# A change to a kernel

A Trainium2 kernel in Tile for eight cores. Each change is traced through the code before it is run; then its result is given, and at the end why.

## The inputs

From the reference program:

~~~python
D_MODEL = 1024
BATCH = 1
SEQ = 1024
DEPTH = 1
HEAD_DIM = 64
ROT_DIM = HEAD_DIM // 4
ROPE_THETA = 500000.0
NSA_HEADS = 8
NSA_KV_GROUPS = 2
NSA_HPG = NSA_HEADS // NSA_KV_GROUPS
CMP_BLOCK = 32
CMP_STRIDE = 16
CMP_HIDDEN = 256
SLC_BLOCK = 64
SLC_TOPK = 16
WINDOW = 512
NSA_QBLOCK = 64
FORCED_SCORE = 1e4
HGRN_HEADS = 4
HGRN_DK = 64
HGRN_DV = 64
HGRN_CHUNK = 64
MEM_HEADS = 4
MEM_TOKENS = 256
NSA_WIDTH = NSA_HEADS * HEAD_DIM
NSA_KV_WIDTH = NSA_KV_GROUPS * HEAD_DIM
HGRN_WIDTH = HGRN_HEADS * HGRN_DK
MEM_WIDTH = MEM_HEADS * HEAD_DIM
MIX_WIDTH = NSA_WIDTH + HGRN_WIDTH + MEM_WIDTH
IN_SIZES = (NSA_WIDTH, NSA_KV_WIDTH, NSA_KV_WIDTH, NSA_KV_WIDTH, NSA_KV_WIDTH, NSA_KV_WIDTH, NSA_KV_WIDTH,
            3 * NSA_HEADS, HGRN_WIDTH, HGRN_WIDTH, HGRN_WIDTH, HGRN_WIDTH, MEM_WIDTH)
IN_WIDTH = sum(IN_SIZES)
D_FF = 2816
EPS = 1e-6
MASK_VALUE = -1e30
kernel_name = "hybrid_nsa_hgrn2_memory_macaron"
~~~

The reference program's inputs, by name, type and shape, before any split over the cores:

~~~text
x: bfloat16 [1, 1024, 1024]
mem: bfloat16 [1, 256, 1024]
ffn1_norm: bfloat16 [1, 1024]
ffn1_w_gate: bfloat16 [1, 1024, 2816]
ffn1_w_up: bfloat16 [1, 1024, 2816]
ffn1_w_down: bfloat16 [1, 2816, 1024]
mix_norm: bfloat16 [1, 1024]
w_in: bfloat16 [1, 1024, 2584]
w_out: bfloat16 [1, 1024, 1024]
nsa_q_norm: bfloat16 [1, 64]
nsa_k_norm: bfloat16 [1, 64]
cmp_pos_k: bfloat16 [1, 32, 64]
cmp_w1_k: bfloat16 [1, 2048, 256]
cmp_w2_k: bfloat16 [1, 256, 64]
cmp_pos_v: bfloat16 [1, 32, 64]
cmp_w1_v: bfloat16 [1, 2048, 256]
cmp_w2_v: bfloat16 [1, 256, 64]
nsa_out_norm: bfloat16 [1, 512]
hgrn_lb_logits: bfloat16 [2, 256]
hgrn_out_norm: bfloat16 [1, 256]
mem_norm: bfloat16 [1, 1024]
mem_w_k: bfloat16 [1, 1024, 256]
mem_w_v: bfloat16 [1, 1024, 256]
mem_q_norm: bfloat16 [1, 64]
mem_k_norm: bfloat16 [1, 64]
mem_out_norm: bfloat16 [1, 256]
ffn2_norm: bfloat16 [1, 1024]
ffn2_w_gate: bfloat16 [1, 1024, 2816]
ffn2_w_up: bfloat16 [1, 1024, 2816]
ffn2_w_down: bfloat16 [1, 2816, 1024]
~~~

## The kernel

This version passes the check below. Parts that the changes do not touch are left out, as marked.

~~~python
from contextlib import ExitStack
import numpy as np
import ml_dtypes
import concourse.bass as bass
from concourse import mybir
F32 = mybir.dt.float32
F16 = mybir.dt.float16
BF16 = mybir.dt.bfloat16
U16 = mybir.dt.uint16
ACT = mybir.ActivationFunctionType
ALU = mybir.AluOpType
AX = mybir.AxisListType
D = 1024
FF = 2816
EPS = 1e-6
ASC = 1.0 / 64.0
BIG = 60000.0
NEG = -1e30
GROUPS = [list(range(8))]
C_K, C_V, PW1 = 0, 256, 516
# ... lines 21 to 25 left out
def _u16(a):
    a = np.ascontiguousarray(a)
    return a.view(np.uint16).reshape(a.shape[0], -1)
def _consts():
    i = np.arange(128)
    own = np.where(i[None, :] <= i[:, None], 0.0, NEG)
    far = np.where(i[None, :] > i[:, None], 0.0, NEG)
    masks = np.concatenate([np.eye(128), own, far, own.T, far.T], axis=1)
    masks = masks.astype(ml_dtypes.bfloat16)
    id16 = np.eye(128, dtype=np.float16)
    pos = np.arange(1024, dtype=np.float32)
    inv = (np.float32(500000.0) ** (-(np.arange(0, 16, 2, dtype=np.float32) / np.float32(16)))).astype(np.float32)
    ang = pos[:, None] * inv[None, :]
    c, sn = np.cos(ang), np.sin(ang)
    rope = np.concatenate([c, c, -sn, sn], axis=1).astype(np.float32)
    bm = np.zeros((8, 12 * 128), np.float16)
    for p in range(8):
        for r in range(8):
            if r >= p:
                bm[p, r * 128:(r + 1) * 128] = -BIG
        for j in range(4):
            if p - 4 + j < 0:
# ... lines 48 to 54 stand in the diff
            sv[p, :, r] = float(r < p)
            sv[p, :, 8 + r] = 1.0 - float(r < p)
    hm = np.zeros((4, 128, 128), np.uint16)
    s, t = np.meshgrid(i, i, indexing="ij")
    for li, L in enumerate([64, 32, 16]):
        hm[li] = (s // (2 * L) == t // (2 * L)) & ((s // L) % 2 == 0) & ((t // L) % 2 == 1)
    hm[3] = (s // 16 == t // 16) & (s <= t)
# ... lines 62 to 68 stand in the diff
    es = ExitStack()
    with es:
        _body(tc, nc, ins, outs, es)
def _body(tc, nc, ins, outs, es):
    pid = nc.partition_id()
    C = {k: nc.inline_tensor(v, name="c_" + k) for k, v in _consts().items()}
    cp = es.enter_context(tc.sbuf_pool(name="const", bufs=1))
    wp = es.enter_context(tc.sbuf_pool(name="wff", bufs=9))
    op = es.enter_context(tc.sbuf_pool(name="outer", bufs=1))
    a2 = es.enter_context(tc.sbuf_pool(name="act2", bufs=2))
    pb = es.enter_context(tc.psum_pool(name="pb", bufs=8))
    V, S, G, T = nc.vector, nc.scalar, nc.gpsimd, nc.tensor
    E_ = mybir.EngineType
    es.enter_context(tc.manual_schedule(engines={E_.PE, E_.Activation, E_.DVE, E_.Pool, E_.SP}))
    def bank(shape, dt=F32):
        return pb.tile(shape, dt, name="bank", tag="bank")
    es1 = ExitStack()
    ep = es1.enter_context(tc.sbuf_pool(name="early", bufs=1))
    fix = cp.tile([128, 1312], U16, name="fix")
    id16 = fix[:, 0:128].bitcast(F16)
    masks = fix[:, 128:768].bitcast(BF16)
    idb, m_own, m_far, m_ownT, m_farT = [masks[:, j * 128:(j + 1) * 128] for j in range(5)]
    hmk = fix[:, 768:1280].rearrange("p (a b) -> p a b", a=4)
    d16 = fix[:, 1280:1312].bitcast(F32).rearrange("p (h i) -> p h i", h=4)
# ... lines 93 to 104 stand in the diff
    nc.scalar.dma_start(out=vecs[0:8, :], in_=ins["ffn1_norm"][0].rearrange("(a b) -> a b", b=128))
    nc.scalar.dma_start(out=fix[:], in_=C["fix"][:, :])
    load_x(0, 1)
    load_x(1, 1)
    load_x(2, 1)
    load_x(3, 1)
    wg = ep.tile([128, 8, FS], BF16, name="wg")
    nc.sync.dma_start(out=wg[:], in_=ins["ffn1_w_gate"][0].rearrange("(k p) f -> p k f", p=128))
    wu = ep.tile([128, 8, FS], BF16, name="wu")
    nc.sync.dma_start(out=wu[:], in_=ins["ffn1_w_up"][0].rearrange("(k p) f -> p k f", p=128))
    load_x(4, 2)
    load_x(6, 2)
    wd = ep.tile([128, 3, D], BF16, name="wd")
    nc.sync.dma_start(out=wd[:, 0:2, :], in_=ins["ffn1_w_down"][0][0:256, :].rearrange("(k p) d -> p k d", p=128))
    nc.sync.dma_start(out=wd[0:96, 2, :], in_=ins["ffn1_w_down"][0][256:352, :])
    for j, nm in enumerate(["mix_norm", "ffn2_norm", "mem_norm"]):
        nc.gpsimd.dma_start(out=vecs[8 * j + 8:8 * j + 16, :], in_=ins[nm][0].rearrange("(a b) -> a b", b=128))
    for r0, n, nm in [(32, 4, "nsa_out_norm"), (36, 2, "hgrn_out_norm"), (38, 2, "mem_out_norm")]:
        nc.gpsimd.dma_start(out=vecs[r0:r0 + n, :], in_=ins[nm][0].rearrange("(a b) -> a b", b=128))
    nc.gpsimd.dma_start(out=vecs[40:44, :], in_=ins["hgrn_lb_logits"][:, :].rearrange("l (a b) -> (l a) b", b=128))
    for j, nm in enumerate(["nsa_q_norm", "nsa_k_norm", "mem_q_norm", "mem_k_norm"]):
        nc.gpsimd.dma_start(out=hgain[:, j, :], in_=ins[nm][0:1, :].broadcast_to([128, 64]))
    S.preload_act_table_set("natural_log_exp_and_others")
    epsb = cp.tile([128, 1], F32, name="epsb")
# ... lines 129 to 136 stand in the diff
        S.activation(dst, ss, ACT.Ln, bias=epsb[:dst.shape[0], 0:1], scale=1.0 / n)
        S.activation(dst, dst, ACT.Exp, scale=-0.5)
    def sumsq(dst, src, n):
# ... lines 140 to 146 stand in the diff
    ssx = [op.tile([128, 4], F32, name="ssx%d" % i) for i in range(2)]
    def x_stat(hf):
        for t in range(0, 4, 2):
            sumsq(ssx[hf][:, t:t + 1], xa[:, 4 * hf + t, :], D)
            sumsq_v(ssx[hf][:, t + 1:t + 2], xa[:, 4 * hf + t + 1, :], D)
            rstd_of(ssx[hf][:, t:t + 2], ssx[hf][:, t:t + 2], D)
        for t in range(4):
            V.tensor_scalar(dgx[:, 4 * hf + t, :], id16, ssx[hf][:, t:t + 1], None, ALU.mult)
    def x_T(hf):
        sl = slice(4 * hf, 4 * hf + 4)
        for k in range(8):
# ... lines 158 to 162 left out
            else:
                S.activation(hTa[:, k, sl, :], pt[:], ACT.Copy, scale=gains[:, k:k + 1])
    FT = [(0, 128), (128, 128), (256, 96)]
    aT1 = ep.tile([128, 3, 8, 128], F16, name="aT1")
    def up_mm(hf, fi):
        sl = slice(4 * hf, 4 * hf + 4)
        f0, fw = FT[fi]
        pg, pu = bank([128, 4, 128]), bank([128, 4, 128])
        for ps, tw in ((pg, wg), (pu, wu)):
# ... lines 172 to 174 left out
    def up_act(hf, fi, pg, pu):
        sl = slice(4 * hf, 4 * hf + 4)
        f0, fw = FT[fi]
# ... lines 178 to 198 left out
    nc.scalar.dma_start(out=ownt[:], in_=C["own"][bass.ds(pid * 128, 128), :])
    def chunk():
        return wp.tile([128, 8, 512], BF16, name="wchunk", tag="wchunk")
    def win_tile(c0, w):
        t = chunk()
        nc.sync.dma_start(out=t[:, :, :w], in_=ins["w_in"][0][:, c0:c0 + w].rearrange("(k p) f -> p k f", p=128))
        return t
    memc = chunk()[:].rearrange("p a b -> p (a b)")
    memx = memc[:, 0:2 * D].rearrange("p (k d) -> p k d", k=2)
    memh = memc[:, 2 * D:4 * D].bitcast(F16).rearrange("p (k t) -> p k t", k=8)
    nc.sync.dma_start(out=memx, in_=ins["mem"][0].rearrange("(k p) d -> p k d", p=128))
    w_mkv = chunk()
    w_mk, w_mv = w_mkv[:, :, 0:256], w_mkv[:, :, 256:512]
    nc.sync.dma_start(out=w_mk, in_=ins["mem_w_k"][0].rearrange("(k p) f -> p k f", p=128))
    nc.sync.dma_start(out=w_mv, in_=ins["mem_w_v"][0].rearrange("(k p) f -> p k f", p=128))
# ... lines 214 to 217 left out
    w1, w2, pos = {}, {}, {}
    for a in "kv":
        w1[a] = chunk()[:].rearrange("p a b -> p (a b)").rearrange("p (k f) -> p k f", f=256)
        nc.sync.dma_start(out=w1[a], in_=ins["cmp_w1_" + a][0].rearrange("(k p) f -> p k f", p=128))
        w2[a] = cp.tile([128, 2, 64], BF16, name="w2" + a)
        nc.sync.dma_start(out=w2[a][:], in_=ins["cmp_w2_" + a][0].rearrange("(k p) f -> p k f", p=128))
        pos[a] = cp.tile([16, 128], BF16, name="pos" + a)
# ... lines 225 to 231 stand in the diff
    for t in (ksa, kwa):
        G.memset(t[64:96].rearrange("p a b c -> p (a b c)"), 0.0)
# ... lines 234 to 240 stand in the diff
        G.memset(t[96:97].rearrange("p a b -> p (a b)"), BIG)
    vm = op.tile([128, 2, 4, 65], F16, name="vm")
    G.memset(vm[:, :, :, 64:65], 1.0)
    def scaled_T(src, r, mul, gcol, dst, ks, evac=("V", "A")):
        dg = a2.tile([128, 128], F16, name="dg")
        V.tensor_scalar(dg[:], id16, r, mul, ALU.mult, ALU.mult)
        plain_T(src, dg[:], gcol, dst, ks, evac)
    def plain_T(src, dg, gcol, dst, ks, evac=("V", "A")):
        ks = list(ks)
        for i in range(0, len(ks), 4):
# ... lines 251 to 253 left out
            for j, k in enumerate(kk):
                T.matmul(pt[:, j, :], src[:, k * 128:(k + 1) * 128], dg, start=True, stop=True)
            if evac[(i // 4) % len(evac)] == "V":
                V.tensor_tensor(dst[:, kk[0]:kk[0] + n, :], pt[:, :n, :], gains[:, gcol + kk[0]:gcol + kk[0] + n].unsqueeze(2).to_broadcast([128, n, 128]), ALU.mult)
            else:
                for j, k in enumerate(kk):
                    S.activation(dst[:, k, :], pt[:, j, :], ACT.Copy, scale=gains[:, gcol + k:gcol + k + 1])
    def proj(wt, w, hT):
        ps = bank([128, 512])
        for k in range(8):
            T.matmul(ps[:, :w], hT[:, k, :], wt[:, k, :w], start=k == 0, stop=k == 7)
        return ps
# ... lines 266 to 272 left out
    def head_sq(srcs):
        sq = a2.tile([128, 8, 64], F32, name="sq")
# ... lines 275 to 288 left out
    def bch(r, n):
        return r.unsqueeze(2).to_broadcast([128, n, 64])
    def sigmoid(dst, src):
        S.activation(dst, src, ACT.Relu, bias=c80[:, 0:1])
        S.activation(dst, dst, ACT.Exp, bias=c80[:, 0:1], scale=-1.0)
        S.activation(dst, dst, ACT.Ln, bias=one1[:, 0:1])
        S.activation(dst, dst, ACT.Exp, scale=-1.0)
    def sig_steps(pairs):
        for i in range(4):
            for dst, src in pairs:
                if i == 0:
                    S.activation(dst, src, ACT.Relu, bias=c80[:, 0:1])
                elif i == 1:
                    S.activation(dst, dst, ACT.Exp, bias=c80[:, 0:1], scale=-1.0)
                elif i == 2:
                    S.activation(dst, dst, ACT.Ln, bias=one1[:, 0:1])
                else:
                    S.activation(dst, dst, ACT.Exp, scale=-1.0)
            yield
    x1 = op.tile([128, D], F32, name="x1")
    x1s = op.tile([128, D], F16, name="x1s")
    ss1 = op.tile([128, 4], F32, name="ss1")
# ... lines 311 to 322 left out
    def down(c0, w):
        pt = piece(part, c0, w)
        m = 512 // w
        for t in range(0, 8, m):
            po = bank([128, m, w])
# ... lines 328 to 361 left out
    def mem_post(t, pk):
        sq = head_sq([pk[:, 0]])
        S.copy(vm[:, t, :, 0:64], pk[:, 1])
        kmf = a2.tile([128, 4, 64], F32, name="kmf")
        V.tensor_tensor(kmf[:], pk[:, 0], hg(3, 4), ALU.mult)
        rm = head_fin(sq)
        kmn = a2.tile([128, 4, 64], F16, name="kmn")
        V.tensor_tensor(kmn[:], kmf[:], bch(rm, 4), ALU.mult)
        return kmn
    def mem_T(t, kmn):
        ptm = bank([64, 4, 128], F16)
        for h in range(4):
            T.transpose(ptm[:, h, :], kmn[:, h, :], id16)
        S.copy(kmT[:, :, t * 128:(t + 1) * 128], ptm[:])
    lbt = op.tile([128, 4], F32, name="lbt")
    V.tensor_tensor(lbt[:, 0:2], gains[:, 40:42], gains[:, 42:44], ALU.subtract)
    sigmoid(lbt[:, 0:2], lbt[:, 0:2])
    V.tensor_scalar(lbt[:, 2:4], lbt[:, 0:2], -1.0, 1.0, ALU.mult, ALU.add)
    ppos = bank([128, 2, 16])
    for ai, a in enumerate("kv"):
        T.matmul(ppos[:, ai, :], pos[a][:], idb[:16, :16], start=True, stop=True)
    posT = op.tile([128, 2, 16], F32, name="posT")
    S.copy(posT[:], ppos[:])
    pk0 = mem_mm(0)
    kmn0 = mem_post(0, pk0)
    x1_piece(0, *PIECES[0])
    pk1 = mem_mm(1)
# ... lines 389 to 395 stand in the diff
        rstd_of(r[:], r[:], d)
        return r
    hT = ap.tile([128, 8, 128], F16, name="hT", tag="hT")
    r1 = sum_rstd(ss1, 3, D)
    mem_T(0, kmn0)
    scaled_T(x1s, r1[:, 0:1], 1.0 / ASC, 8, hT, range(8))
    pay1r = ap.tile([128, PW1], U16, name="pay1")
    pay1 = pay1r[:].bitcast(F16)
    ev1r = ap.tile([128, 12, PW1], U16, name="every1")
    every1 = ev1r[:].bitcast(F16)
    vpay = pay1[:, C_V:C_V + 260].rearrange("p (j d) -> p j d", d=65)
    G.memset(vpay[:, :, 64:65], 1.0)
    G.memset(ev1r[:, 0:4, :], 0)
    ps_kv = proj(w_kv, 512, hT)
# ... lines 410 to 412 left out
    sqk = a2.tile([128, 8, 64], F32, name="sq")
    S.activation(sqk[:, 0:2, :], kv3[:, 4:6, :], ACT.Square)
    V.tensor_tensor(kn[:, :, 0, :], kv3[:, 4:6, :], hg(1, 2), ALU.mult)
    ps_kw = proj(w_kw, 280, hT)
# ... lines 417 to 464 left out
    gates = ap.tile([128, 8, 3], F32, name="gates")
    gf = gates[:].rearrange("p h c -> p (h c)")
# ... lines 467 to 482 left out
    V.tensor_tensor(qr[:], qn[:], bch(rq, 8), ALU.mult)
    ptq = bank([64, 8, 128], F16)
    for h in range(8):
        T.transpose(ptq[:, h, :], qr[:, h, :], id16)
    ps_ig = proj(w_ig, 512, hT)
    mxs = ap.tile([128, 8, 3], F32, name="mxs")
    mxw = ap.tile([128, 8, 2], F32, name="mxw")
    facs = ap.tile([128, 3, 8], F32, name="facs")
    ob = ap.tile([128, 8, 64], F32, name="ob")
    mixh = ap.tile([128, D], F16, name="mixh")
# ... lines 493 to 495 left out
    def bc4(m):
        return m.unsqueeze(1).to_broadcast([128, 4, 128])
    def masked4(mask, lhs, rhs):
        ps = bank([128, 4, 128])
        T.matmul(ps[:], idb, bc4(mask), start=True, stop=True)
        for j in range(4):
            T.matmul(ps[:, j, :], lhs(j), rhs(j), start=False, stop=True, skip_group_check=True)
        return ps
    def mx_own(g):
        ps = masked4(m_own, lambda j: qA[:, g * 4 + j, :], lambda j: ksa[:, g, 0, :])
        V.tensor_reduce(mxs[:, g * 4:g * 4 + 4, 0], ps[:], AX.X, ALU.max)
# ... lines 507 to 514 stand in the diff
    def mx_win(g, j):
        h = g * 4 + j
        ps = bank([128, 4, 128])
        T.matmul(ps[:], qA[:, h, :], kwa[:, g, 0:4, :], start=True, stop=True)
        T.matmul(ps[:, 0, :], idb, m_own, start=False, stop=True, skip_group_check=True)
        V.tensor_reduce(mxw[:, h, 1:2], ps[:].rearrange("p a b -> p (a b)"), AX.X, ALU.max)
    def mx_fin(g, br):
        qt, mx = ((qS, mxs), (qW, mxw))[br]
        nm = a2.tile([128, 4], F32, name="nm")
        V.tensor_reduce(nm[:], mx[:, g * 4:g * 4 + 4, :], AX.X, ALU.max, negate=True)
        nmz = a2.tile([128, 4, 4], F16, name="nmz")
        V.tensor_tensor(nmz[:], nm[:].unsqueeze(2).to_broadcast([128, 4, 4]), d16, ALU.mult)
        return qt, nmz
    def mx_fin2(g, f):
        qt, nmz = f
        pn = bank([128, 4, 128])
        for h in range(4):
            T.matmul(pn[64:68, h, :], nmz[:, h, :], id16, start=True, stop=True)
        S.copy(qt[64:68, g * 4:g * 4 + 4, :], pn[64:68])
    def vsl(g, j):
        if j == 0:
            return vpay[:, g, :]
        return every1[:, 3 + j, C_V + g * 65:C_V + g * 65 + 65]
    def vwn(g, j):
        if j == 0:
            return vpay[:, 2 + g, :]
        return vwin[:, j if j < 4 else 0, g, :]
    def p_score(g, br, j):
        qt, kt = ((qS, ksa), (qW, kwa))[br]
        ps = bank([128, 4, 128])
        mask = m_ownT if j == 0 else (m_farT if (br == 1 and j == 4) else None)
        if mask is not None:
            T.matmul(ps[:], idb, bc4(mask), start=True, stop=False)
        T.matmul(ps[:], kt[:, g, j, :], qt[:, g * 4:g * 4 + 4, :], start=mask is None, stop=True)
        P = a2.tile([128, 4, 128], F16, name="P", bufs=4)
        S.activation(P[:], ps[:], ACT.Exp)
        return P
    def p_val(po, g, br, j, P):
# ... lines 553 to 573 stand in the diff
    vwin = ap.tile([128, 4, 2, 65], F16, name="vwin")
    def gather_w(g):
        G.tensor_copy(kwa[0:64, g, 1:4, :], wk[:, g, 1:4, :])
        G.tensor_copy(kwa[0:64, g, 4, :], wk[:, g, 0, :])
    fg = ap.tile([128, 2, 128], F32, name="fg")
    for p in range(2):
        V.tensor_scalar(fg[:, p, :], sgf[:, 2 + p, :], lbt[:, 2 + p:3 + p], lbt[:, p:p + 1], ALU.mult, ALU.add)
    lf = ap.tile([128, 2, 128], F32, name="lf")
    S.activation(lf[:], fg[:], ACT.Ln)
    S.copy(qA[0:64, 0:4, :], ptq[:, 0:4, :])
    kh = ap.tile([128, 2, 128], F32, name="kh")
    V.tensor_scalar(kh[:], fg[:], -1.0, 1.0, ALU.mult, ALU.add)
    V.tensor_copy(qA[0:64, 4:8, :], ptq[:, 4:8, :])
    gather_w(0)
    E = ap.tile([128, 7, 256], F32, name="E", tag="E")
    for p in range(2):
        V.tensor_tensor_scan(E[:, 5, p * 128:(p + 1) * 128], ones[:], lf[:, p, :], 0.0, ALU.mult, ALU.add)
    b = E[:, 5, :]
    bv = b.rearrange("p (n l) -> p n l", l=128)
    V.tensor_tensor(E[:, 6, :].rearrange("p (n l) -> p n l", l=128), bv[:, :, 127:128].to_broadcast([128, 2, 128]), bv, ALU.subtract)
    Ex = ap.tile([128, 2, 256], F32, name="Ex", tag="s2", bufs=6)
# ... lines 595 to 601 stand in the diff
    q2 = qh[:].rearrange("p a t -> p (a t)")
    k2 = kh[:].rearrange("p a t -> p (a t)")
    for li, L in enumerate([64, 32, 16]):
        bv = b.rearrange("p (n l) -> p n l", l=2 * L)
        G.tensor_tensor(E[:, li, :].rearrange("p (n l) -> p n l", l=2 * L), bv,
                        bv[:, :, L - 1:L].to_broadcast([128, 128 // L, 2 * L]), ALU.subtract)
    V.tensor_tensor(Z[:, 6, :], Ex[:, 1, :], k2, ALU.mult)
    mx_sel(0, 0, 0)
    pke = bank([128, 2, 128], BF16)
    for p in range(2):
        T.transpose(pke[:, p, :], Z[:, 6, p * 128:(p + 1) * 128], idb)
    keT = ap.tile([128, 2, 128], BF16, name="keT")
    S.copy(keT[:], pke[:])
    S.copy(pay2[:, C_T:C_T + 128], psT[:].rearrange("p a b c d -> p (a b c d)"))
    bv = b.rearrange("p (n l) -> p n l", l=16)
    V.scalar_tensor_tensor(qh[:], sgf[:, 0:2, :], 0.125, psqf[:, 0:2, :], ALU.mult, ALU.mult)
    V.tensor_tensor(E[:, 3, :].rearrange("p (n l) -> p n l", l=16), bv, bv[:, :, 7:8].to_broadcast([128, 16, 16]), ALU.subtract)
    V.tensor_scalar(E[:, 4, :], E[:, 3, :], -1.0, None, ALU.mult)
    mx_sel(0, 0, 1)
    mx_sel(0, 1, 0)
# ... lines 622 to 626 left out
    S.copy(stp[:, 128:130], Ex[:, 0, :].rearrange("p (a t) -> p a t", a=2)[:, :, 127])
    S.copy(stp[:, 0:128], pst[:].rearrange("p a b -> p (a b)"))
    ev2r = ap.tile([128, 8, PW2], U16, name="every2")
# ... lines 630 to 634 left out
    gh = ap.tile([128, 256], F32, name="gh")
    S.copy(gh[:], ps_ig[:, 256:512])
    sgg = ap.tile([128, 256], F32, name="sgg", tag="s2", bufs=6)
    gate = cp.tile([1, 8], U16, name="gate")
    nc.sync.dma_start(out=gate[:], in_=ev2r[0:1, 7, 0:8])
    w_o = []
    for c in range(2):
# ... lines 642 to 666 stand in the diff
        sq = head_sq([qm3])
        qmf = a2.tile([128, 4, 64], F32, name="kmf")
        V.tensor_tensor(qmf[:], qm3, hg(2, 4), ALU.mult)
        return sq, qmf
    def mem_q1b(f):
        sq, qmf = f
        return head_fin(sq), qmf
    def mem_q1c(f):
        rm, qmf = f
        qmn = ap.tile([128, 4, 64], F16, name="qmn")
        V.tensor_tensor(qmn[:], qmf[:], bch(rm, 4), ALU.mult)
        return qmn
    def mem_q2(qmn):
        ptm = bank([64, 4, 128], F16)
        for h in range(4):
            T.transpose(ptm[:, h, :], qmn[:, h, :], id16)
        qmT = ap.tile([64, 4, 128], F16, name="qmT")
        S.copy(qmT[:], ptm[:])
# ... lines 685 to 694 left out
    def mem_pT():
        pmT = ap.tile([128, 8, 128], F16, name="pmT", tag="pmT")
# ... lines 697 to 715 left out
    def hg_z():
        E03 = E[:, 0:3, :]
        V.scalar_tensor_tensor(E03, E03, -1.0, E03, ALU.mult, ALU.min)
        S.activation(E[:, 0:5, :], E[:, 0:5, :], ACT.Exp)
        for li, L in enumerate([64, 32, 16]):
            for half, src in ((0, k2), (1, q2)):
                vw = lambda a: a.rearrange("p (n h l) -> p n h l", h=2, l=L)[:, :, half, :]
                G.tensor_tensor(vw(Z[:, li, :]), vw(E[:, li, :]), vw(src), ALU.mult)
        G.tensor_tensor(Z[:, 3, :], E[:, 3, :], q2, ALU.mult)
        G.tensor_tensor(Z[:, 4, :], E[:, 4, :], k2, ALU.mult)
        G.tensor_tensor(Z[:, 5, :], Ex[:, 0, :], q2, ALU.mult)
    def hg_intra(hh):
        r = slice(hh * 64, hh * 64 + 64)
        pA = bank([128, 2, 128])
        T.matmul(pA[:].rearrange("a b c -> a (b c)"), id16, zer[:, 0:256], start=True, stop=True)
        for p in range(2):
            for li, L in enumerate([64, 32, 16]):
                for n in range(64 // L):
                    s0 = 2 * L * n
                    c = p * 128 + s0
                    T.matmul(pA[s0:s0 + L, p, s0 + L:s0 + 2 * L], Z[r, li, c:c + L], Z[r, li, c + L:c + 2 * L],
                             start=False, stop=True, skip_group_check=True)
        pD = bank([128, 2, 128])
        for p in range(2):
            c = slice(p * 128, p * 128 + 128)
            T.matmul(pD[:, p, :], Z[r, 4, c], Z[r, 3, c], start=True, stop=True)
        S.copy(ATv[:, :, hh, :], pA[:])
        V.copy_predicated(ATv[:, :, hh, :], hmk[:, 3:4, :].to_broadcast([128, 2, 128]), pD[:])
# ... lines 744 to 750 stand in the diff
        G.tensor_tensor(decm[:], decm[:], svt[:, 8:16].unsqueeze(2).to_broadcast([128, 8, 2]), ALU.add)
        G.memset(wsuf[:, 6, :], 1.0)
        for r in range(5, -1, -1):
            G.tensor_tensor(wsuf[:, r, :], wsuf[:, r + 1, :], decm[:, r + 1, :], ALU.mult)
        G.tensor_tensor(wsuf[:, 0:7, :], wsuf[:, 0:7, :], svt[:, 0:7].unsqueeze(2).to_broadcast([128, 7, 2]), ALU.mult)
# ... lines 756 to 764 stand in the diff
        for hd in range(4):
            T.matmul(poh[:, hd, :], AT[:, hd, :], vh[:, hd, :], start=True, stop=True)
        ohi = ap.tile([128, 4, 64], F32, name="ohi", tag="s2", bufs=6)
        pois = []
        for hh in range(2):
            poi = bank([128, 2, 64])
            r = slice(hh * 64, hh * 64 + 64)
            for p in range(2):
                T.matmul(poi[:, p, :], Z[r, 5, p * 128:(p + 1) * 128], stb[r, p, :], start=True, stop=True)
            pois.append(poi)
        for hh in range(2):
            S.copy(ohi[:].rearrange("t (p h) v -> t p h v", h=2)[:, :, hh, :], pois[hh][:])
        V.tensor_tensor(oh[:], poh[:], ohi[:], ALU.add)
        return head_sq([oh[:]])
    def hg_out2(sq):
        return head_fin(sq)
    def hg_out3(rh):
# ... lines 782 to 787 stand in the diff
        eT = ev2[:, :, C_T:C_T + 128].rearrange("p r (h b j n) -> p r h b j n", h=2, b=2, j=4)
        for ht in range(2):
            hv = hid[:, ht].rearrange("p j (r n) -> p j r n", n=8)
            ea = eT[:, :, ht, 0].rearrange("p r j n -> p j r n")
            eb = eT[:, :, ht, 1].rearrange("p r j n -> p j r n")
# ... lines 793 to 801 stand in the diff
        for j in range(4):
            a = "kv"[j // 2]
            for ht in range(2):
# ... lines 805 to 811 stand in the diff
        rstd_of(ssc[:], ssc[:], 64)
        return sqc, ssc
    def cmp_kv2(f):
        sqc, ssc = f
        kcn = ap.tile([64, 2, 64], F16, name="kcn")
        V.tensor_tensor(kcn[:], sqc[:], ssc[:].unsqueeze(2).to_broadcast([64, 2, 64]), ALU.mult)
        return kcn
    def cmp_kT(kcn):
        ptkc = bank([64, 2, 64], F16)
# ... lines 821 to 867 stand in the diff
        if todo:
            g, br, j = todo.pop(0)
            queue.append((g, br, j, p_score(g, br, j)))
        if len(queue) > 2 or not todo:
            pv_pop()
# ... lines 873 to 882 stand in the diff
    mx_sel(0, 2, 0)
    mem_T(1, kmn1)
    B("q3", mem_q1c, "q2")
    mx_sel(0, 2, 1)
    next(sg1)
    mx_sel(0, 3, 0)
# ... lines 889 to 895 stand in the diff
    mem_s(0, box["qmT"])
# ... lines 897 to 920 stand in the diff
    mx_fin2(0, box["f01"])
# ... lines 922 to 981 stand in the diff
        if todo or queue:
            P_()
        if fins:
            F_()
    rn = sum_rstd(ssn, 2, 512)
    po = [bank([128, 512]) for _ in range(2)]
    for c in range(2):
# ... lines 989 to 997 stand in the diff
            T.matmul(po[c][:], mT[:, k, :], w_o[c][:, k, :], start=False, stop=k == 3)
# ... lines 999 to 1010 stand in the diff
                for k in range(8):
                    T.matmul(ps[:, j, :], tw[:, k, j * 128:(j + 1) * 128], hT2[:, k, :], start=k == 0, stop=k == 7)
        sg = a2.tile([128, 4, 128], F32, name="sg")
        S.activation(sg[:, :n, :], pg[:, :n, :], ACT.Silu)
        V.scalar_tensor_tensor(aT2[:, ft:ft + n, :], sg[:, :n, :], ASC, pu[:, :n, :], ALU.mult, ALU.mult)
        ft += n
# ... lines 1017 to 1024 stand in the diff
            (recv,) = cc.sems
            inc = cc.remote_dma_broadcast_einops(ya, yb[:], remote_sem=recv, repeat="R p f -> S p R f")
            cc.wait_inc(recv, inc, acquire=[ya])
        ov = outs[0][0].rearrange("(r p) d -> p r d", p=128)
        nc.sync.dma_start(out=ov[:, 0:4, c0:c0 + w], in_=ya[:, 0:4, :])
        nc.scalar.dma_start(out=ov[:, 4:8, c0:c0 + w], in_=ya[:, 4:8, :])
~~~

## The check

Each version is built for the chip and then run in the instruction-level simulator with its race detector on. The run must end, and the outputs must be finite and agree with the reference within bounds. A version can fail by a data race, a semaphore race, a deadlock, NaN or inf, wrong values, a read of memory that it has not written, or a refusal by the build. The simulator fills memory that was never written with NaN and refuses most reads of bytes that still belong to an earlier tile. Tile gives a tile its slot at its first write; tiles of one tag take their slots in the order in which the code first writes them, while other ready work may be reordered; a deadlock over slots is found when the kernel is built. The race detector takes semaphore waits and drains, with what follows from them, as order. Queue order serves between TensorE's matmuls and transposes, except in the row-tile case below; on another engine it does not order a compute instruction's write after an earlier compute instruction's read, whatever the distance. It also counts as data races, when nothing orders them, two engines on one PSUM bank and 32-partition quadrant, reads included; two matmuls from different row tiles of one tiling mode into one bank and quadrant; and two Pool instructions in which different Q7 cores both read or both write the same 16 partitions, the cores being counted from each operand's start partition. A wait on an engine's compute instruction covers its earlier compute instructions. Most reads of SBUF or PSUM bytes last written under another tensor's name are refused, padding included.

## Change 1, to the kernel above

~~~diff
--- before.py
+++ after.py
@@ -48,7 +48,10 @@
                 bm[p, 1024 + j * 128:1024 + (j + 1) * 128] = -BIG
     n = np.arange(64)
     ok = (n[None, :] * 16 + 31 <= np.arange(1024)[:, None]) & (n[None, :] < 63)
-    cm = np.concatenate([np.where(ok, 0.0, NEG), ok * 1.0], axis=1).astype(ml_dtypes.bfloat16)
+    cm = np.where(ok, 0.0, NEG).astype(ml_dtypes.bfloat16)
+    cmT = np.zeros((8, 128, 128), ml_dtypes.bfloat16)
+    for p in range(8):
+        cmT[p, 0:64] = cm[p * 128:(p + 1) * 128].T
     sv = np.zeros((8, 128, 18), np.float32)
     for p in range(8):
         for r in range(8):
@@ -62,7 +65,7 @@
     d16 = np.broadcast_to(np.eye(4, dtype=np.float32).reshape(1, 16), (128, 16))
     hm = np.ascontiguousarray(hm.transpose(1, 0, 2)).reshape(128, 512)
     fix = np.concatenate([_u16(id16), _u16(masks), hm, _u16(d16)], axis=1)
-    own_t = np.concatenate([_u16(rope), _u16(cm), _u16(sv.reshape(1024, 18))], axis=1)
+    own_t = np.concatenate([_u16(rope), _u16(cm), _u16(cmT.reshape(1024, 128)), _u16(sv.reshape(1024, 18))], axis=1)
     return dict(fix=fix, own=own_t, bm=bm)
 def kernel(tc, ins, outs):
     nc = tc.nc
@@ -93,12 +96,13 @@
     vecs = cp.tile([44, 128], BF16, name="vecs")
     hgain = cp.tile([128, 4, 64], BF16, name="hgains")
     xa = ep.tile([128, 8, D], BF16, name="xa", tag="xa")
-    ownt = cp.tile([128, 64 + 128 + 36], U16, name="ownt")
+    ownt = cp.tile([128, 64 + 192 + 36], U16, name="ownt")
     rope = ownt[:, 0:64].bitcast(F32)
-    cmk = ownt[:, 64:192].bitcast(BF16)
-    svt = ownt[:, 192:228].bitcast(F32)
+    cmk = ownt[:, 64:128].bitcast(BF16)
+    cmkT = ownt[0:64, 128:256].bitcast(BF16)
+    svt = ownt[:, 256:292].bitcast(F32)
     xo = op.tile([128, D], BF16, name="xo")
-    ksa = op.tile([97, 2, 9, 128], F16, name="ksa")
+    ksa = op.tile([97, 2, 8, 128], F16, name="ksa", tag="ksa")
     kwa = op.tile([97, 2, 5, 128], F16, name="kwa")
     def load_x(i, n):
         nc.sync.dma_start(out=xa[:, i:i + n, :], in_=ins["x"][0][i * 128:(i + n) * 128, :].rearrange("(t p) d -> p t d", p=128))
@@ -129,8 +133,9 @@
     one1 = cp.tile([128, 1], F32, name="one1")
     c80 = cp.tile([128, 1], F32, name="c80")
     ones = cp.tile([128, 128], F32, name="ones")
-    zer = cp.tile([128, 512], F16, name="zer")
-    for t, v in ((epsb, EPS), (one1, 1.0), (c80, 80.0), (ones, 1.0), (zer, 0.0)):
+    zer = cp.tile([128, 260], F16, name="zer")
+    on4 = cp.tile([4, 64], F16, name="on4")
+    for t, v in ((epsb, EPS), (one1, 1.0), (c80, 80.0), (ones, 1.0), (zer, 0.0), (on4, 1.0)):
         V.memset(t[:], v)
     gains = cp.tile([128, 44], F32, name="gains")
     def rstd_of(dst, ss, n):
@@ -140,7 +145,7 @@
         junk = a2.tile([128, D], F16, name="junk", bufs=1)
         S.activation(junk[:, :n], src, ACT.Square, accum_out=dst)
     def sumsq_v(dst, src, n):
-        junk = a2.tile([128, D], BF16, name="junkv", bufs=1)
+        junk = a2.tile([128, D], BF16, name="junkv", tag="sq")
         V.tensor_tensor_reduce(out=junk[:, :n], in0=src, in1=src, scale=1.0, scalar=0.0, op0=ALU.mult, op1=ALU.add, accum_out=dst)
     hTa = ep.tile([128, 8, 8, 128], F16, name="hTa", tag="hTa")
     dgx = ep.tile([128, 8, 128], F16, name="dgx")
@@ -225,7 +230,7 @@
         nc.sync.dma_start(out=pos[a][:], in_=ins["cmp_pos_" + a][0].rearrange("(k l) d -> k (l d)", l=2))
     w_ig = win_tile(1816, 512)
     for g in range(2):
-        nc.sync.dma_start(out=ksa[96:97, g, 1:9, :], in_=C["bm"][bass.ds(pid, 1), 0:1024].rearrange("a (b c) -> a b c", c=128))
+        nc.sync.dma_start(out=ksa[96:97, g, 1:8, :], in_=C["bm"][bass.ds(pid, 1), 0:896].rearrange("a (b c) -> a b c", c=128))
         nc.sync.dma_start(out=kwa[96:97, g, 1:4, :], in_=C["bm"][bass.ds(pid, 1), 1152:1536].rearrange("a (b c) -> a b c", c=128))
         nc.sync.dma_start(out=kwa[96:97, g, 4:5, :], in_=C["bm"][bass.ds(pid, 1), 1024:1152].rearrange("a (b c) -> a b c", c=128))
     w_qm = win_tile(2328, 256)
@@ -234,7 +239,7 @@
         G.memset(t[64:68].rearrange("p a b c -> p (a b c)"), 1.0)
         G.memset(t[96:97, :, 0, :], 0.0)
     qA = op.tile([97, 8, 128], F16, name="qA")
-    qS = op.tile([97, 8, 128], F16, name="qS")
+    qS = op.tile([97, 8, 128], F16, name="qS", tag="qS")
     qW = op.tile([97, 8, 128], F16, name="qW")
     for t in (qA, qS, qW):
         G.memset(t[64:96].rearrange("p a b -> p (a b)"), 0.0)
@@ -389,7 +394,8 @@
     x1_piece(1, *PIECES[1])
     x1_piece(2, *PIECES[2])
     es1.close()
-    ap = es.enter_context(tc.sbuf_pool(name="act", bufs=1, reuse_waits="tile"))
+    es2 = ExitStack()
+    ap = es2.enter_context(tc.sbuf_pool(name="act", bufs=1, reuse_waits="tile"))
     def sum_rstd(ss, n, d):
         r = a2.tile([128, 1], F32, name="r1")
         V.tensor_reduce(r[:], ss[:, 0:n], AX.X, ALU.add)
@@ -507,8 +513,9 @@
     def mx_sel(g, j, c):
         h = g * 4 + j
         ps = bank([128, 512])
-        T.matmul(ps[:], qA[:, h, :], ksa[:, g, 1 + 4 * c:5 + 4 * c, :], start=True, stop=True)
-        V.tensor_reduce(mxs[:, h, 1 + c:2 + c], ps[:], AX.X, ALU.max)
+        n = (512, 384)[c]
+        T.matmul(ps[:, :n], qA[:, h, :], ksa[:, g, 1 + 4 * c:1 + 4 * c + n // 128, :], start=True, stop=True)
+        V.tensor_reduce(mxs[:, h, 1 + c:2 + c], ps[:, :n], AX.X, ALU.max)
     def mx_far(g):
         ps = masked4(m_far, lambda j: qA[:, g * 4 + j, :], lambda j: kwa[:, g, 4, :])
         V.tensor_reduce(mxw[:, g * 4:g * 4 + 4, 0], ps[:], AX.X, ALU.max)
@@ -553,21 +560,19 @@
         if j == 0:
             T.matmul(po[:].rearrange("p a b -> p (a b)"), id16, zer[:, 0:260], start=True, stop=True, skip_group_check=True)
         vf = (vsl, vwn)[br]
-        nt = (9, 5)[br]
+        nt = (8, 5)[br]
         for h in range(4):
             T.matmul(po[:, h, :], P[:, h, :], vf(g, j), start=False, stop=j == nt - 1, skip_group_check=True)
     def p_fin(po, g, br, last):
         ls = a2.tile([128, 4], F32, name="ls")
         V.reciprocal(ls[:], po[:, :, 64])
         V.tensor_tensor(facs[:, 1 + br, g * 4:g * 4 + 4], ls[:], gates[:, g * 4:g * 4 + 4, 1 + br], ALU.mult)
-        ot = a2.tile([128, 4, 64], F32, name="ot")
-        V.tensor_tensor(ot[:], po[:, :, 0:64], facs[:, 1 + br, g * 4:g * 4 + 4].unsqueeze(2).to_broadcast([128, 4, 64]), ALU.mult)
+        ot = a2.tile([128, 4, 64], F32, name="ot")[:] if last else ob[:, g * 4:g * 4 + 4, :]
+        V.tensor_tensor(ot, po[:, :, 0:64], facs[:, 1 + br, g * 4:g * 4 + 4].unsqueeze(2).to_broadcast([128, 4, 64]), ALU.mult)
         if last:
             dst = mixh[:, g * 256:g * 256 + 256]
-            V.tensor_tensor(dst.rearrange("p (h d) -> p h d", d=64), ob[:, g * 4:g * 4 + 4, :], ot[:], ALU.add)
+            V.tensor_tensor(dst.rearrange("p (h d) -> p h d", d=64), ob[:, g * 4:g * 4 + 4, :], ot, ALU.add)
             sumsq(ssn[:, g:g + 1], dst, 256)
-        else:
-            V.tensor_tensor(ob[:, g * 4:g * 4 + 4, :], ob[:, g * 4:g * 4 + 4, :], ot[:], ALU.add)
     evk = every1[:, 4:12, C_K:C_K + 256].rearrange("p r (g t) -> p g r t", g=2)
     wsl = every1[:, bass.ds(pid, 4), :]
     wk = wsl[64:128, :, C_K:C_K + 256].rearrange("p r (g t) -> p g r t", g=2)
@@ -595,7 +600,7 @@
     S.activation(Ex[:], E[:, 5:7, :], ACT.Exp)
     vh = ap.tile([128, 4, 64], F16, name="vh")
     S.copy(vh[:], ps_ig[:, 0:256].rearrange("p (h d) -> p h d", d=64))
-    V.tensor_copy(ksa[0:64, 0, 1:9, :], evk[0:64, 0])
+    V.tensor_copy(ksa[0:64, 0, 1:8, :], evk[0:64, 0, 0:7])
     mx_own(0)
     Z = ap.tile([128, 7, 256], BF16, name="Z", tag="Z")
     qh = ap.tile([128, 2, 128], F32, name="qh")
@@ -642,25 +647,27 @@
         t = chunk()
         nc.sync.dma_start(out=t[:], in_=ins["w_out"][0][:, c * 512:(c + 1) * 512].rearrange("(k p) f -> p k f", p=128))
         w_o.append(t)
-    up2 = []
-    f0 = 0
-    for n in (4, 4, 4, 4, 4, 2):
-        w = n * 128
-        pair = []
-        for nm in ("gate", "up"):
-            t = chunk()
-            nc.sync.dma_start(out=t[:, :, :w], in_=ins["ffn2_w_" + nm][0][:, f0:f0 + w].rearrange("(k p) f -> p k f", p=128))
-            pair.append(t)
-        up2.append((n, pair[0], pair[1]))
-        f0 += w
-    dn2 = []
-    for c in range(2):
-        dn2.append([])
-        for f in (0, 8, 16):
-            n = min(8, 22 - f)
-            t = chunk()
-            nc.sync.dma_start(out=t[:, :n, :], in_=ins["ffn2_w_down"][0][f * 128:(f + n) * 128, c * 512:(c + 1) * 512].rearrange("(k p) d -> p k d", p=128))
-            dn2[c].append(t)
+    def ffn2_pieces():
+        f0 = 0
+        for n in (4, 4, 4, 4, 4, 2):
+            w = n * 128
+            for nm in ("gate", "up"):
+                yield ("u", n, ins["ffn2_w_" + nm][0][:, f0:f0 + w].rearrange("(k p) f -> p k f", p=128), w, 8)
+            f0 += w
+        for c in range(2):
+            for f in (0, 8, 16):
+                n = min(8, 22 - f)
+                yield ("d", n, ins["ffn2_w_down"][0][f * 128:(f + n) * 128, c * 512:(c + 1) * 512].rearrange("(k p) d -> p k d", p=128), 512, n)
+    pieces2 = list(ffn2_pieces())
+    tiles2 = []
+    def load2(n, pool, tag):
+        while n and len(tiles2) < len(pieces2):
+            kind, m, src, w, k = pieces2[len(tiles2)]
+            t = pool.tile([128, 8, 512], BF16, name=tag, tag=tag)
+            nc.sync.dma_start(out=t[:, :k, :w], in_=src)
+            tiles2.append(t)
+            n -= 1
+    load2(7, wp, "wchunk")
     def mem_q1():
         ps_qm = proj(w_qm, 256, hT)
         qm3 = ps_qm[:, 0:256].rearrange("p (h d) -> p h d", d=64)
@@ -744,7 +751,7 @@
     sev = ev2[:, :, C_S:C_S + 260].bitcast(F32)
     wsuf = ap.tile([128, 8, 2], F32, name="wsuf")
     stb = ap.tile([128, 2, 64], BF16, name="stb")
-    smk = ap.tile([128, 7, 128], F32, name="smk", tag="s4", bufs=1)
+    smk = ap.tile([128, 7, 128], BF16, name="smk")
     def hg_state():
         decm = ap.tile([128, 8, 2], F32, name="decm")
         G.tensor_tensor(decm[:], sev[:, :, 128:130], svt[:, 0:8].unsqueeze(2).to_broadcast([128, 8, 2]), ALU.mult)
@@ -756,9 +763,10 @@
         for p in range(2):
             G.tensor_tensor(smk[:, :, p * 64:p * 64 + 64], sev[:, 0:7, p * 64:p * 64 + 64], wsuf[:, 0:7, p:p + 1].to_broadcast([128, 7, 64]), ALU.mult)
     def hg_state2():
-        st = ap.tile([128, 128], F32, name="st")
-        V.tensor_reduce(st[:], smk[:].rearrange("p r k -> p k r"), AX.X, ALU.add)
-        V.tensor_copy(stb[:].rearrange("p a b -> p (a b)"), st[:])
+        st = bank([128, 128])
+        for r in range(7):
+            T.matmul(st[:], idb, smk[:, r, :], start=r == 0, stop=r == 6)
+        S.copy(stb[:].rearrange("p a b -> p (a b)"), st[:])
     oh = ap.tile([128, 4, 64], F32, name="oh", tag="s2", bufs=6)
     def hg_out1():
         poh = bank([128, 4, 64])
@@ -782,6 +790,7 @@
         V.tensor_tensor(oh[:], oh[:], bch(rh, 4), ALU.mult)
         V.tensor_tensor(mixh[:, 512:768], oh[:].rearrange("p a b -> p (a b)"), gh[:], ALU.mult)
     hid = ap.tile([128, 2, 4, 64], F32, name="hid", tag="s2", bufs=6)
+    hidc = ap.tile([128, 2, 4, 64], F32, name="hidc", tag="s2", bufs=6)
     hid16 = ap.tile([128, 2, 4, 64], F16, name="hid16")
     sgh = ap.tile([128, 2, 4, 64], F32, name="sgh", tag="s2", bufs=6)
     def cmp_hid():
@@ -793,9 +802,11 @@
             G.tensor_tensor(hv[:, :, :, 0:7], ea[:, :, :, 0:7], eb[:, :, :, 1:8], ALU.add)
             G.tensor_tensor(hv[:, :, 0:7, 7], ea[:, :, 0:7, 7], eb[:, :, 1:8, 0], ALU.add)
             G.tensor_copy(hv[:, :, 7, 7], ea[:, :, 7, 7])
+        G.tensor_scalar(hidc[:], hid[:], -80.0, None, ALU.max)
     def cmp_sig():
         V.tensor_tensor(hid16[:], hid[:], sgh[:], ALU.mult)
-    vc = ap.tile([64, 2, 64], F16, name="vc")
+    vc = ap.tile([64, 2, 65], F16, name="vc")
+    G.memset(vc[:, :, 64:65], 1.0)
     kcT = ap.tile([64, 2, 64], F16, name="kcT")
     def cmp_kv():
         pc = bank([64, 4, 64])
@@ -805,7 +816,7 @@
                 T.matmul(pc[:, j, :], hid16[:, ht, j, :], w2[a][:, ht, :], start=ht == 0, stop=ht == 1)
         sqc = ap.tile([64, 2, 64], F32, name="sqc", tag="s2", bufs=6)
         S.activation(sqc[:], pc[:, 0:2, :], ACT.Square)
-        S.copy(vc[:], pc[:, 2:4, :])
+        S.copy(vc[:, :, 0:64], pc[:, 2:4, :])
         ssc = ap.tile([64, 2], F32, name="ssc")
         V.tensor_reduce(ssc[:], sqc[:], AX.X, ALU.add)
         V.tensor_tensor(sqc[:], pc[:, 0:2, :], hgain[0:64, 1:2, :].to_broadcast([64, 2, 64]), ALU.mult)
@@ -821,47 +832,54 @@
         for g in range(2):
             T.transpose(ptkc[:, g, :], kcn[:, g, :], id16[0:64, 0:64])
         S.copy(kcT[:], ptkc[:])
-    pcs = ap.tile([128, 8, 64], F32, name="pcs", tag="s2", bufs=6)
-    pc16 = ap.tile([128, 8, 64], F16, name="pc16")
-    lc = ap.tile([128, 8], F32, name="lc")
     def cmp_s():
         psc = bank([128, 8, 64])
-        T.matmul(psc[:], idb, cmk[:, 0:64].unsqueeze(1).to_broadcast([128, 8, 64]), start=True, stop=True)
+        T.matmul(psc[:], idb, cmk.unsqueeze(1).to_broadcast([128, 8, 64]), start=True, stop=True)
         for h in range(8):
             T.matmul(psc[:, h, :], qA[0:64, h, :], kcT[:, h // 4, :], start=False, stop=True, skip_group_check=True)
         mc = ap.tile([128, 8], F32, name="mc")
-        V.tensor_reduce(mc[:], psc[:], AX.X, ALU.max)
-        V.tensor_tensor(pcs[:], psc[:], bch(mc[:], 8), ALU.subtract)
-        S.activation(pcs[:], pcs[:], ACT.Exp)
-    def cmp_p():
-        V.tensor_tensor(pc16[:], pcs[:], cmk[:, 64:128].unsqueeze(1).to_broadcast([128, 8, 64]), ALU.mult)
-        V.tensor_reduce(lc[:], pc16[:], AX.X, ALU.add)
-        V.tensor_scalar(lc[:], lc[:], 1e-30, None, ALU.max)
-        V.reciprocal(lc[:], lc[:])
-        V.tensor_tensor(facs[:, 0, :], lc[:], gates[:, :, 0], ALU.mult)
-    def cmp_pT():
-        ptpc = bank([64, 8, 128], F16)
-        for h in range(8):
-            T.transpose(ptpc[:, h, :], pc16[:, h, :], id16)
-        pcT = ap.tile([64, 8, 128], F16, name="pcT", tag="pmT")
-        V.tensor_copy(pcT[:], ptpc[:])
-        return pcT
-    def cmp_o(pcT):
-        poc = bank([128, 8, 64])
-        for h in range(8):
-            T.matmul(poc[:, h, :], pcT[:, h, :], vc[:, h // 4, :], start=True, stop=True)
-        V.tensor_tensor(ob[:], poc[:], bch(facs[:, 0, :], 8), ALU.mult)
+        V.tensor_reduce(mc[:], psc[:], AX.X, ALU.max, negate=True)
+        nmz = ap.tile([128, 8, 4], F16, name="nmzc")
+        for g in range(2):
+            V.scalar_tensor_tensor(nmz[:, 4 * g:4 * g + 4, :], mc[:, 4 * g:4 * g + 4].unsqueeze(2).to_broadcast([128, 4, 4]), BIG, d16, ALU.min, ALU.mult)
+        return nmz
+    nrow = ap.tile([4, 8, 128], F16, name="nrow")
+    def cmp_n(nmz):
+        for g in range(2):
+            pn = bank([4, 4, 128])
+            for h in range(4):
+                T.matmul(pn[:, h, :], nmz[:, 4 * g + h, :], id16, start=True, stop=True)
+            S.copy(nrow[:, 4 * g:4 * g + 4, :], pn[:])
+    def cmp_p(g):
+        ps = bank([64, 4, 128])
+        T.matmul(ps[:], idb[0:64, 0:64], cmkT.unsqueeze(1).to_broadcast([64, 4, 128]), start=True, stop=False)
+        T.matmul(ps[:], kcT[:, g, :], qA[0:64, 4 * g:4 * g + 4, :], start=False, stop=False)
+        T.matmul(ps[:], on4[:], nrow[:, 4 * g:4 * g + 4, :], start=False, stop=True)
+        P = a2.tile([128, 4, 128], F16, name="P", bufs=4)
+        S.activation(P[0:64], ps[:], ACT.Exp)
+        return P
+    def cmp_o(g, P):
+        po = bank([128, 4, 65])
+        for h in range(4):
+            T.matmul(po[:, h, :], P[0:64, h, :], vc[:, g, :], start=True, stop=True)
+        ls = a2.tile([128, 4], F32, name="ls")
+        V.tensor_scalar(ls[:], po[:, :, 64], 1e-30, None, ALU.max)
+        V.reciprocal(ls[:], ls[:])
+        V.tensor_tensor(facs[:, 0, g * 4:g * 4 + 4], ls[:], gates[:, g * 4:g * 4 + 4, 0], ALU.mult)
+        ot = a2.tile([128, 4, 64], F32, name="ot")
+        V.tensor_tensor(ot[:], po[:, :, 0:64], facs[:, 0, g * 4:g * 4 + 4].unsqueeze(2).to_broadcast([128, 4, 64]), ALU.mult)
+        G.tensor_tensor(ob[:, g * 4:g * 4 + 4, :], ob[:, g * 4:g * 4 + 4, :], ot[:], ALU.add)
     box = {}
     def B(k, f, *a):
         box[k] = f(*[box[x] for x in a])
-    units = [(0, 0, j) for j in range(9)] + [(0, 1, j) for j in range(5)] + [(1, 0, j) for j in range(9)] + [(1, 1, j) for j in range(5)]
+    units = [(0, 0, j) for j in range(8)] + [(0, 1, j) for j in range(5)] + [(1, 0, j) for j in range(8)] + [(1, 1, j) for j in range(5)]
     todo, queue = list(units), []
     def pv_pop():
         g, br, j, P = queue.pop(0)
         if j == 0:
             box["po"] = bank([128, 4, 65])
         p_val(box["po"], g, br, j, P)
-        if j == (9, 5)[br] - 1:
+        if j == (8, 5)[br] - 1:
             fins.append((box["po"], g, br))
     fins = []
     def P_():
@@ -873,10 +891,23 @@
     def F_():
         po, g, br = fins.pop(0)
         p_fin(po, g, br, br == 1)
+    sg1 = sig_steps([(gf, gf), (sgg[:], gh[:])])
+    def cmp_sigs():
+        S.activation(sgh[:], hidc[:], ACT.Exp, scale=-1.0)
+        yield
+        S.activation(sgh[:], sgh[:], ACT.Ln, bias=one1[:, 0:1])
+        yield
+        S.activation(sgh[:], sgh[:], ACT.Exp, scale=-1.0)
+        yield
+    sg2 = cmp_sigs()
+    G.tensor_copy(qS[0:64], qA[0:64])
     B("q1", mem_q1)
     hg_z()
-    sg1 = sig_steps([(gf, gf), (sgg[:], gh[:])])
-    sg2 = sig_steps([(sgh[:], hid[:])])
+    G.tensor_copy(ksa[0:64, 1, 1:8, :], evk[0:64, 1, 0:7])
+    G.tensor_copy(qW[0:64], qA[0:64])
+    cmp_hid()
+    gather_w(1)
+    G.tensor_copy(vwin[:].rearrange("p r g d -> p r (g d)"), wsl[:, :, C_V + 130:C_V + 260])
     B("q2", mem_q1b, "q1")
     mx_sel(0, 1, 1)
     next(sg1)
@@ -889,7 +920,6 @@
     mx_sel(0, 3, 1)
     B("qmT", mem_q2, "q3")
     B("f00", lambda: mx_fin(0, 0))
-    V.tensor_copy(qS[0:64], qA[0:64])
     mx_far(0)
     next(sg1)
     mx_win(0, 0)
@@ -897,24 +927,19 @@
     mx_win(0, 1)
     mx_fin2(0, box["f00"])
     next(sg1)
+    G.tensor_tensor(gh[:], gh[:], sgg[:], ALU.mult)
+    hg_state()
     mx_win(0, 2)
     P_()
     mem_s(1, box["qmT"])
-    cmp_hid()
-    gather_w(1)
-    G.tensor_tensor(gh[:], gh[:], sgg[:], ALU.mult)
-    G.tensor_copy(vwin[:].rearrange("p r g d -> p r (g d)"), wsl[:, :, C_V + 130:C_V + 260])
-    hg_state()
     mx_win(0, 3)
     P_()
-    V.tensor_copy(ksa[0:64, 1, 1:9, :], evk[0:64, 1])
     B("f01", lambda: mx_fin(0, 1))
     mx_own(1)
+    P_()
     next(sg2)
-    P_()
-    V.tensor_copy(qW[0:64], qA[0:64])
+    mx_sel(1, 0, 0)
     B("pmT", mem_pT)
-    mx_sel(1, 0, 0)
     P_()
     next(sg2)
     mx_sel(1, 0, 1)
@@ -922,60 +947,60 @@
     P_()
     next(sg2)
     mx_sel(1, 1, 0)
-    P_()
-    next(sg2)
+    cmp_sig()
+    P_()
+    mx_sel(1, 1, 1)
     B("pom", mem_pv, "pmT")
-    mx_sel(1, 1, 1)
-    cmp_sig()
-    P_()
+    P_()
+    B("c1", cmp_kv)
     mx_sel(1, 2, 0)
     P_()
-    B("c1", cmp_kv)
     mx_sel(1, 2, 1)
+    B("c2", cmp_kv2, "c1")
     P_()
     mx_sel(1, 3, 0)
-    B("c2", cmp_kv2, "c1")
     mem_fin(box["pom"])
     P_()
+    cmp_kT(box["c2"])
     mx_sel(1, 3, 1)
     P_()
-    cmp_kT(box["c2"])
     B("f10", lambda: mx_fin(1, 0))
     mx_far(1)
     P_()
+    B("nz", cmp_s)
     mx_win(1, 0)
     P_()
-    cmp_s()
+    mx_win(1, 1)
     mx_fin2(1, box["f10"])
-    mx_win(1, 1)
-    P_()
+    P_()
+    cmp_n(box["nz"])
     mx_win(1, 2)
     P_()
-    cmp_p()
+    F_()
     mx_win(1, 3)
     P_()
+    B("cP0", lambda: cmp_p(0))
     B("f11", lambda: mx_fin(1, 1))
     hg_intra(0)
     P_()
-    B("pcT", cmp_pT)
+    cmp_o(0, box["cP0"])
     P_()
     mx_fin2(1, box["f11"])
     hg_intra(1)
     P_()
-    cmp_o(box["pcT"])
+    B("cP1", lambda: cmp_p(1))
     F_()
     P_()
-    F_()
     hg_state2()
-    P_()
     scaled_T(mixh, ssy[:, 1:2], 1.0, 32, mT, (6, 7))
     P_()
+    cmp_o(1, box["cP1"])
+    P_()
     B("h1", hg_out1)
     P_()
     B("h2", hg_out2, "h1")
     P_()
     hg_out3(box["h2"])
-    P_()
     P_()
     plain_T(mixh, id16, 32, mT, (4, 5), evac=("V",))
     while todo or queue or fins:
@@ -989,9 +1014,7 @@
         for i, k in enumerate((6, 7, 4, 5)):
             T.matmul(po[c][:], mT[:, k, :], w_o[c][:, k, :], start=i == 0, stop=False)
     scaled_T(mixh, rn[:, 0:1], 1.0, 32, mT, range(4), evac=("V",))
-    x2 = ap.tile([128, D], F32, name="x2", tag="s4")
-    x2s = ap.tile([128, D], F16, name="x2s", tag="Z")
-    ss2 = ap.tile([128, 2], F32, name="ss2")
+    x2, x2s, ss2 = x1, x1s, ss1
     for c in range(2):
         cs = slice(c * 512, c * 512 + 512)
         for k in range(4):
@@ -999,12 +1022,17 @@
         V.tensor_tensor(x2[:, cs], po[c][:], x1[:, cs], ALU.add)
         sumsq(ss2[:, c:c + 1], x2[:, cs], 512)
         V.tensor_scalar(x2s[:, cs], x2[:, cs], ASC, None, ALU.mult)
-    hT2 = ap.tile([128, 8, 128], F16, name="hT", tag="hT")
+    hT2 = op.tile([128, 8, 128], F16, name="hT2", tag="qS")
+    es2.close()
+    wp2 = es.enter_context(tc.sbuf_pool(name="wff2", bufs=8, reuse_waits="tile"))
+    load2(8, wp2, "wchunk2")
+    load2(9, wp, "wchunk")
     r2 = sum_rstd(ss2, 2, D)
     scaled_T(x2s, r2[:, 0:1], 1.0 / ASC, 16, hT2, range(8))
-    aT2 = ap.tile([128, 22, 128], F16, name="aT2", tag="E")
+    aT2 = op.tile([128, 22, 128], F16, name="aT2", tag="ksa")
     ft = 0
-    for n, tg, tu in up2:
+    for gi, n in enumerate((4, 4, 4, 4, 4, 2)):
+        tg, tu = tiles2[2 * gi], tiles2[2 * gi + 1]
         pg, pu = bank([128, 4, 128]), bank([128, 4, 128])
         for ps, tw in ((pg, tg), (pu, tu)):
             for j in range(n):
@@ -1017,8 +1045,8 @@
     for pi, (c0, w) in enumerate([(0, 256), (256, 256), (512, 256), (768, 128), (896, 128)]):
         po = bank([128, 512])
         for f in range(22):
-            T.matmul(po[:, :w], aT2[:, f, :], dn2[c0 // 512][f // 8][:, f % 8, c0 % 512:c0 % 512 + w], start=f == 0, stop=f == 21)
-        yb = ap.tile([128, w], BF16, name="yb%d" % pi)
+            T.matmul(po[:, :w], aT2[:, f, :], tiles2[12 + 3 * (c0 // 512) + f // 8][:, f % 8, c0 % 512:c0 % 512 + w], start=f == 0, stop=f == 21)
+        yb = op.tile([128, w], BF16, name="yb%d" % pi)
         V.scalar_tensor_tensor(yb[:], po[:, :w], 0.5 / ASC, x2[:, c0:c0 + w], ALU.mult, ALU.add)
         ya = wp.tile([128, 8, 512], BF16, name="wchunk", tag="wchunk")[:].rearrange("p a b -> p (a b)")[:, 0:8 * w].rearrange("p (r f) -> p r f", f=w)
         with tc.collective(replica_groups=GROUPS, shared_outs=[ya], sems=1) as cc:
~~~

### Trace

1. Hunks in order.
- Constants: `cm` becomes mask only (64 columns), `cmT` is added, `own_t` is widened.
- `ownt`, `cmk`, `cmkT`, `svt` are re-sliced; `ksa` goes to 8 blocks with a tag.
- `zer` shrinks to 260 columns; `on4` is new; `junkv` takes tag "sq".
- The `bm` loads are cut to 896 columns; `qS` gets a tag.
- The "act" pool moves to `es2`.
- `mx_sel` uses 512 or 384 columns; `nt` is 8.
- `p_fin` writes `ob` directly when not `last`.
- FFN loads become `load2`.
- `smk` is BF16 and `hg_state2` runs on TensorE.
- `hidc` is added; `vc` gets a ones column.
- The compressed branch becomes `cmp_s`, `cmp_n`, `cmp_p(g)`, `cmp_o(g, P)`.
- The schedule is reordered.
- The tail reuses `x1`, `x1s`, `ss1`, and adds `hT2`, `wff2`, `aT2` and `yb` in "outer".

2. Widths of `own_t`: rope is 32 fp32, so 64 u16 columns; cm is 64, cmT 128, sv 36, together 292. `ownt` is 64 + 192 + 36 = 292. `svt` at column 256 starts at byte 512, a multiple of 4. `cmkT = ownt[0:64, 128:256]` meets `cmT[p, 0:64]`. These agree.

3. Does dropping block 8 of `ksa` lose keys? `bm` holds -BIG where `r >= p`; for r = 7 that is every p from 0 to 7, so the block never contributes. `mx_sel` with c = 1 reads blocks 5:8, three of 128, which is 384. `evk[0:64, 0, 0:7]` fills 1:8. `vsl` reaches `every1[:, 10]`. Consistent.

4. `zer` readers that are printed take `[:, 0:256]` and `[:, 0:260]`. Other readers may lie in left-out lines; nothing is concluded from them.

5. Compressed scores. `mc` is the negated max. On an all-masked row it is 1e30, and `ALU.min` with BIG gives 60000, which fp16 holds. `cmp_n` forms a [4, 128] row block per head from `d16`, and `on4` sums its four rows. In `cmp_p` the first matmul has `start=True` over all [64, 512] columns, and the next two add. A masked entry is about -1e30, so Exp gives 0; the ones column sums to 0, is raised to 1e-30, and `ot` is 0 times a finite factor. The three matmuls all start at partition 0, so they are not different row tiles of one mode. Finite and legal.

6. `smk` in BF16 summed by seven `idb` matmuls into one bank, `start=r == 0`: one ordinary accumulation group, evacuated by `S.copy`. `G.tensor_tensor` for `smk` and for `ob` touches only SBUF, as the Trainium skill's PSUM page requires of GpSimd.

7. Tail. Pieces number 12 + 6 = 18: `load2(7)`, `load2(8)`, then only 3 of the 9 asked for. Indices 12 to 17 are the down pieces, matching `12 + 3 * (c0 // 512) + f // 8`. Slots of "wchunk": `w_o` two plus seven makes nine; the last three reuse `w_o[0]`, `w_o[1]` and piece 0, each read before it is needed. After `es2.close()` the printed lines read no "act" tile: `x2`, `hT2`, `aT2`, `yb` are in "outer". No cycle shows.

8. P slots: at most two queued, one from `cmp_p` and one new score are live, four in all, against `bufs=4`. Between `cP1` and `cmp_o(1)` there are two `P_()` calls; the second takes the slot that the first pop freed. This closes.

9. Who writes `ob` before `cmp_o` reads it? The old `cmp_o` wrote all of `ob[:]` and `p_fin` added. Now `p_fin` with `last` false writes `ob[:, g * 4:g * 4 + 4, :]`, and `cmp_o` does `G.tensor_tensor(ob[...], ob[...], ot[:], ALU.add)`. So the F_ for (g, 0) must precede `cmp_o(g)`. While `todo` holds units, `P_` scores one unit per call and pops only when `len(queue) > 2`, so call k pops unit k - 3. Units: (0,0) are 0 to 7, (0,1) 8 to 12, (1,0) 13 to 20, (1,1) 21 to 25.

10. Count of `P_()` calls: 1 after `mx_win(0, 2)`, 2 after `mx_win(0, 3)`, 3 after `mx_own(1)`, 4 after `pmT`, 5 after `mx_fin2(0, box["f01"])`, 6 after `cmp_sig`, 7 after `pom`, 8 after `mx_sel(1, 2, 0)`, 9 after `c2`, 10 after `mem_fin`, 11 after `mx_sel(1, 3, 1)`, 12 after `mx_far(1)`, 13 after `mx_win(1, 0)`, 14 after `mx_fin2(1, box["f10"])`, 15 after `mx_win(1, 2)`. Call 10 pops unit 7, so the `F_()` after call 15 finalises (0,0) and writes heads 0 to 3. Call 15 pops unit 12, so (0,1) is second in `fins`.

11. Group 0: `cmp_o(0, ...)` comes after call 17, behind that F_. The second `F_()`, after call 19, takes (0,1) with `last` true, after `cmp_o(0)`. Group 0 is in order.

12. Group 1: `cP1` follows call 19; call 20, `hg_state2`, `scaled_T`, call 21, then `cmp_o(1, box["cP1"])`. Call 21 pops unit 18. Unit 20, the last of (1,0), is popped only by call 23, after `B("h1", hg_out1)`. Both explicit `F_()` calls are spent; (1,0) is finalised only in the closing `while todo or queue or fins` loop.

13. So at `cmp_o(1)` no printed line has written `ob[:, 4:8, :]`: the tile gained its slot by (0,0), which wrote heads 0 to 3 only. GpSimd reads the other half unwritten. "act" was opened after `es1.close()`, so those bytes may also be the old contents of "early" tiles. The left-out lines next to `ob`'s creation show no initialisation, and the old code needed none. Program order fixes the read first, on every schedule. Even were it harmless, the later (1,0) `p_fin` would overwrite `ob` and drop the compressed term for heads 4 to 7.

14. Weighing: the remaining places close, and step 13 is certain. The first symptom should be the refused read of unwritten or foreign bytes at the GpSimd add; NaN or wrong heads 4 to 7 would come only behind it. Forecast: the version fails on that read.

Verdict before the run: it reads memory that it has not written, or goes out of bounds (chance of passing: 4 in 100).

### Result

The version read memory that it had not written, or went out of bounds.

~~~text
concourse.bass_interp.WorkerFailure: Worker process crashed during simulation: 1 (exit code 1), 2 (exit code 1), 3 (exit code 1), 4 (exit code 1), 5 (exit code 1), 6 (exit code 1), 7 (exit code 1), 8 (exit code 1)
Worker 1 raised RuntimeError: Attempt to read data for sbuf tensor ob_1018 (id: 109) accessed memory that's potentially conflicting with
- rcv_495 (line 317, id: 65)
(The other workers' errors are in this exception's `raised`, and on stderr.)
~~~

## Trying a fix

Steps 9, 12 and 13 found it: worker 1's refused `ob_1018` read is `cmp_o(1)` adding heads 4 to 7, whose bytes still belong to `rcv_495`. Group 1 needs `F_()` for (1,0), then `cmp_o(1)`, before (1,1) is finalised; group 0 already has that order.

~~~diff
--- before.py
+++ after.py
@@ -989,5 +989,4 @@
     hg_intra(1)
     P_()
-    B("cP1", lambda: cmp_p(1))
     F_()
     P_()
@@ -995,8 +994,10 @@
     scaled_T(mixh, ssy[:, 1:2], 1.0, 32, mT, (6, 7))
     P_()
+    B("cP1", lambda: cmp_p(1))
+    P_()
+    B("h1", hg_out1)
+    P_()
+    F_()
     cmp_o(1, box["cP1"])
-    P_()
-    B("h1", hg_out1)
-    P_()
     B("h2", hg_out2, "h1")
     P_()
~~~

Call 23 pops unit 20, so the new `F_()` finds (1,0) and writes heads 4 to 7 before the add; (1,1) is finalised only in the closing loop. `cmp_p(1)` moves behind call 21, so two calls still separate it from its use and four P slots suffice. One accumulator bank is released earlier. What remains is a second fault, in the tail's reused slots or in numerics, that the refusal hid; a pass is likely. Chance of passing: 85 in 100.

The patched version passed the check.

By the code group 1 now follows group 0's order, and the pass bears out that this removes the refused read; the patched version was not run on a chip. The patch cures the fault by moving calls and by naming the `F_()` of (1, 0), which the closing loop made before, ahead of `cmp_o(1)`; the add of heads 4 to 7 now depends on that write. It gives up the early place of `cmp_p(1)` and `cmp_o(1)` among the score units. Zeroing `ob` first and letting the non-last `p_fin` add would also serve, at the price of the direct write. The two hunks were tested only together.

## Why change 1 failed

The check's rule decides: most reads of SBUF or PSUM bytes last written under another tensor's name are refused, and the GpSimd add's read of `ob` is one of them. Before the change `cmp_o` wrote all of `ob[:]` before any `p_fin` added to it, so the order of the groups' `F_()` calls did not matter.

On a chip the values of the failing version, which was not run there, would be wrong too: by the code the later `p_fin` of (1, 0) overwrites heads 4 to 7, so the compressed term is lost whatever the stale bytes held.

The trace in hindsight. The forecast was right. Step 12 decided it, with step 13 drawing the read. In step 1 the list is loose: `wff2` is a pool of its own and not part of "outer". Step 13 left open the left-out lines near the creation of `ob` and whether old contents lay there; the refusal settles both, since an `ob` already written would not have been refused. The overwritten term that step 13 also foresaw is absent from the patched version, because there (1, 0) writes first and `cmp_o(1)` adds afterwards. The pass bears out steps 7 and 8 as far as the check goes: nothing in the tail or in the P slots stopped the run.

To carry over. When the first writer of an accumulator moves from one whole-tile write to a per-group write, count the schedule for every group and check that each group's write precedes its first add; group 0 in order says nothing of group 1.
